# A change to a kernel

A Trainium2 kernel in raw Bass. Each change is traced through the code before it is run; then its result is given, and at the end why.

## The inputs

From the reference program:

~~~python
D_MODEL = 1024
BATCH = 1
SEQ = 512
DEPTH = 2
GRID_W = 64
CTX_LEN = 256
HEAD_DIM = 64
A_HEADS = 8
A_KV_HEADS = 2
B_HEADS = 8
WIN_R = 8
WIN_C = 16
C_HEADS = 4
C_DK = 128
C_DV = 128
CONV_K = 5
CHUNK = 64
Q_BLOCK = 128
D_FF = 4 * D_MODEL
N_BRANCH = 3
ROPE_BASE = 10000.0
EPS = 1e-6
A_Q = A_HEADS * HEAD_DIM
A_KV = A_KV_HEADS * HEAD_DIM
B_W = B_HEADS * HEAD_DIM
C_K = C_HEADS * C_DK
C_V = C_HEADS * C_DV
BRANCH_W = A_Q
IN_SPLITS = (A_Q, A_KV, A_KV, B_W, B_W, B_W, 2 * C_K + C_V, C_V, 2 * C_HEADS, 2 * C_HEADS, N_BRANCH * D_MODEL)
IN_OFFSETS = [int(o) for o in np.cumsum(IN_SPLITS)[:-1]]
N_IN = sum(IN_SPLITS)
F32 = jnp.float32
kernel_name = 'hybrid_dit_gqa_natten_gdelta'
_drawn_inputs = setup_inputs
def setup_inputs(seed: int = 0) -> dict:
    key = jax.random.key(seed)
    ks = jax.random.split(key, 24)
    def nrm(k, shape, scale):
        return scale * jax.random.normal(k, shape, F32)
    def gain(k, shape):
        return 1.0 + 0.02 * jax.random.normal(k, shape, F32)
    dt = jnp.exp(jax.random.uniform(ks[10], (DEPTH, 2, C_HEADS), F32, math.log(1e-3), math.log(1e-1)))
    return {
        'x': nrm(ks[0], (BATCH, SEQ, D_MODEL), 1.0),
        'c': nrm(ks[1], (BATCH, D_MODEL), 1.0),
        'ctx': nrm(ks[2], (BATCH, CTX_LEN, D_MODEL), 1.0),
        'c_ctx': nrm(ks[3], (D_MODEL,), 1.0),
        'w_mod': nrm(ks[4], (DEPTH, D_MODEL, 6 * D_MODEL), 0.5 * D_MODEL ** -0.5),
        'b_mod': nrm(ks[5], (DEPTH, 6 * D_MODEL), 0.01),
        'norm_mix': gain(ks[6], (DEPTH, D_MODEL)),
        'w_in': nrm(ks[7], (DEPTH, D_MODEL, N_IN), D_MODEL ** -0.5),
        'q_norm_a': gain(ks[8], (DEPTH, HEAD_DIM)),
        'k_norm_a': gain(ks[9], (DEPTH, HEAD_DIM)),
        'rpb_b': nrm(ks[11], (DEPTH, B_HEADS, 2 * WIN_R - 1, 2 * WIN_C - 1), 0.1),
        'conv_c': nrm(ks[12], (DEPTH, CONV_K, 2 * C_K + C_V), CONV_K ** -0.5),
        'a_log_c': jnp.log(jax.random.uniform(ks[13], (DEPTH, 2, C_HEADS), F32, 1.0, 16.0)),
        'dt_bias_c': dt + jnp.log(-jnp.expm1(-dt)),
        'o_norm_c': gain(ks[14], (DEPTH, C_DV)),
        'w_branch': nrm(ks[15], (DEPTH, N_BRANCH, BRANCH_W, D_MODEL), BRANCH_W ** -0.5),
        'w_out': nrm(ks[16], (DEPTH, D_MODEL, D_MODEL), D_MODEL ** -0.5),
        'norm_ffn': gain(ks[17], (DEPTH, D_MODEL)),
        'w_ffn1': nrm(ks[18], (DEPTH, D_MODEL, D_FF), D_MODEL ** -0.5),
        'w_ffn2': nrm(ks[19], (DEPTH, D_FF, D_MODEL), D_FF ** -0.5),
        'norm_final': gain(ks[20], (D_MODEL,)),
    }
def setup_inputs(seed=0):
    import zlib
    import numpy as np
    out = dict(_drawn_inputs(seed))
    spreads = {}
    factors = {'b_mod': 2.698,
     'norm_mix': 8.0,
     'q_norm_a': 8.0,
     'k_norm_a': 8.0,
     'rpb_b': 23.861,
     'o_norm_c': 8.0,
     'norm_ffn': 4.414,
     'norm_final': 8.768}
    for name, (base, spread) in spreads.items():
        noise = np.random.default_rng([zlib.crc32(name.encode()), seed]).standard_normal(out[name].shape)
        drawn = base * np.exp(spread * noise) if base else spread * noise
        out[name] = jnp.asarray(drawn.astype(out[name].dtype))
    for name, factor in factors.items():
        out[name] = (out[name] * factor).astype(out[name].dtype)
    return out
~~~

## The kernel

This version passes the check below. Parts that the changes do not touch are left out, as marked.

~~~python
from contextlib import ExitStack
import numpy as np
import concourse.bass as bass
from concourse import mybir
F32 = mybir.dt.float32
F32R = mybir.dt.float32r
ALU = mybir.AluOpType
ACT = mybir.ActivationFunctionType
AX = mybir.AxisListType
P = 128
D = 1024
KC = D // P
LAT, CTX = 512, 256
TOK = LAT + CTX
TT, LT = TOK // P, LAT // P
DEPTH = 2
GRID_W, ROWS = 64, LAT // 64
HD = 64
A_H, A_KV, B_H, C_H = 8, 2, 8, 4
WIN_R, WIN_C = 8, 16
# ... lines 21 to 24 left out
SCALE = HD ** -0.5
O_QA, O_KA, O_VA, O_QB, O_KB, O_VB, O_QKV, O_Z, O_BETA, O_A, O_GATE = (
    int(v) for v in np.cumsum([0, 512, 128, 128, 512, 512, 512, 1536, 512, 8, 8]))
# ... lines 28 to 35 stand in the diff
    c = np.zeros((P, C_N), np.float32)
    i = np.arange(P)
    same = (i[:, None] // 64) == (i[None, :] // 64)
    c[:, C_ID:C_ID + P] = np.eye(P)
    c[:, C_ONE:C_ONE + P] = 1
    c[:, C_BLK:C_BLK + P] = same
    for m in range(0, P, 2):
        c[m + 1, C_ROT + m] = -1
# ... lines 44 to 51 stand in the diff
    pos = np.where((pair < 16)[:, None], (t // GRID_W)[None, :], (t % GRID_W)[None, :]).astype(np.float32)
    ang = pos * freq[pair % 16][:, None]
    c[:, C_COS:C_COS + LAT] = np.cos(ang)
    c[:, C_SIN:C_SIN + LAT] = np.sin(ang)
    half = i // 64
    for pat, (q0, k0) in enumerate(((2, 1), (0, 0), (6, 4))):
        col = 8 * (q0 + half) + i % 8
        c0 = np.clip(col - WIN_C // 2, 0, GRID_W - WIN_C)
# ... lines 60 to 67 left out
    def mark(self, *key, by=1):
        self.n += by
        self.book[(self.name,) + key] = self.n
        return self.sem, by
    def at(self, *key):
        if self.book["final"]:
            return self.sem, self.book[(self.name,) + key]
        return self.sem, 1
def program(nc, a, out, x_store, skew, bias_rows, z_store, book):
    book["final"] = book.get("final", False)
    with ExitStack() as ctx:
        def sb(name, shape):
            return ctx.enter_context(nc.sbuf_tensor(name, shape, F32))
# ... lines 81 to 89 left out
        cst = sb("cst", [P, C_N])
# ... lines 91 to 99 left out
        R = sb("R", [P, RN])
# ... lines 101 to 108 left out
        def r(at, *shape):
            n = int(np.prod(shape))
            v = R[:, at:at + n]
            if len(shape) == 2:
                v = v.rearrange("p (a b) -> p a b", a=shape[0])
            if len(shape) == 3:
                v = v.rearrange("p (a b c) -> p a b c", a=shape[0], b=shape[1])
            return v
        ident, ones, blk, rot = (cst[:, c:c + P] for c in (C_ID, C_ONE, C_BLK, C_ROT))
        oC, oA, oB = r(0, 4, TOK), r(3072, 4, TOK), r(6144, 4, TOK)
        S0 = 9216
# ... lines 120 to 122 left out
        xT = r(XT0, KC, TOK)
        fin_T = r(0, KC, TOK)
# ... lines 125 to 132 stand in the diff
        csq, crr = r(U0 + 4096, 2, TOK), r(U0 + 6144, 2, TOK)
        vT4 = r(12288, 4, TOK)
        baT = r(9216, TOK)
        siluz, z_early = r(U0, 4, TOK), r(U0 + 9216, 4, TOK)
        osq = r(6144, TT, 512)
        bg = sb("bg", [P, TT, 16])
        gt = sb("gt", [P, TT, 8])
        gtmp = sb("gtmp", [P, TT, 8])
        gcs = sb("gcs", [P, TT, 32])
        gex = sb("gex", [P, TT, 4, 8])
        nbeta = sb("nbeta", [P, TT, 8])
# ... lines 144 to 157 left out
        mT = r(S0, KC, TOK)
        gsig = r(S0 + 6144, 2, TOK)
        prow = sb("prow", [P, P])
        craw_c = sb("craw_c", [P, 2, KC])
# ... lines 162 to 168 stand in the diff
        m_cum, m_strict, m_aq = ("UI", "LI"), ("LS", "US"), ("UI", "LI")
        def want_out(l, t):
            return l == 0 or t < LT
# ... lines 172 to 182 stand in the diff
        w_full = [ctx.enter_context(nc.semaphore(f"w_full{i}")) for i in range(NRAW)]
        params_in, cond_in, consts_in = sig("params_in"), sig("cond_in"), sig("consts_in")
# ... lines 185 to 189 left out
        act_done, dve_done, pool_done, pe_done = sig("act_done"), sig("dve_done"), sig("pool_done"), sig("pe_done")
        abc_in, out_done, skewed, z_saved, z_back = (sig(n) for n in ("abc_in", "out_done", "skewed", "z_saved", "z_back"))
# ... lines 192 to 194 left out
        def take(pe, *key):
            n = turn["n"]
            turn["n"] += 1
            book[("ps",) + key] = n
            if n >= 4:
                pe.wait_ge(ps_free[n % 4], 2 * (n // 4))
            return PS[n % 4]
        def full(*key):
            n = book.get(("ps",) + key, 0) if book["final"] else 0
            return ps_full[n % 4], n // 4 + 1
        def filled(*key):
            return ps_full[book[("ps",) + key] % 4], 1
        def pair(*key):
            return PS[book.get(("ps",) + key, 0) % 4]
        def free(*key, by=2):
            return ps_free[book.get(("ps",) + key, 0) % 4], by
        def read(*key):
            n = book.get(("ps",) + key, 0) if book["final"] else 0
            return ps_free[n % 4], 2 * (n // 4 + 1)
        def read_first(*key):
            sem, n = read(*key)
            return sem, n - 1
# ... lines 217 to 227 left out
        def cols(w, l, c0, n=P, r0=0, rn=KC):
# ... lines 229 to 301 left out
        def _(pe):
# ... lines 303 to 353 left out
            def attention(l):
# ... lines 355 to 357 left out
                for p in range(len(work) + 2):
                    if p < len(work):
# ... lines 360 to 379 left out
                        for c0, (n0, n1) in runs:
                            for u in range(2):
                                lo = HD * u
# ... lines 383 to 386 left out
                    if p >= 2:
# ... lines 388 to 400 left out
                        for b in range(nk):
                            for u in range(2):
                                c0 = HD * (hp // 2 if br == "A" else 2 * hp + u)
# ... lines 404 to 410 left out
                        last.then_inc(*pe_done.mark("O", l, p - 2))
                    if 1 <= p <= len(work):
                        br, hp, t = work[p - 1]
                        nk = key_tiles(br, t)
                        for u in range(2):
                            pe.wait_ge(*act_done.at("exp", l, p - 1, u))
                            for b in range(nk):
                                to = PS[2][:, 512 * u + P * b:512 * u + P * b + P] if b < 4 else \
                                    PS[3][:, 256 * u + P * (b - 4):256 * u + P * (b - 4) + P]
# ... lines 420 to 425 stand in the diff
                    pe.wait_ge(*act_done.at("sq", l, which, k))
                    for t0, t1 in ((0, LAT), (LAT, TOK))[:1 if ntok == LAT else 2]:
                        last = mm(ps[:, t0:t1], ones, sq_n[:, k % 2, t0:t1], start=(k == 0), stop=(k == KC - 1))
                    if k < KC - 1:
                        last.then_inc(*pe_done.mark("ss", l, which, k))
                last.then_inc(*filled("ss", l, which))
            pe.wait_ge(*consts_in.at())
            for l in range(DEPTH):
# ... lines 434 to 454 left out
                for p in range(15):
# ... lines 456 to 471 left out
                    if p == 4:
# ... lines 473 to 483 left out
                        last.then_inc(*filled("gc", l))
                    if p >= 3 and c_order[p - 3] < 8:
# ... lines 486 to 490 left out
                        last.then_inc(*filled("css", l, j))
                    if 5 <= p < 9:
                        turn_values(("ktok", l, p - 5), kT[:, p - 5, :], dve_done.at("l2", l, p - 1), ktok)
                    if 6 <= p < 10:
                        turn_values(("vtok", l, p - 6), vT4[:, p - 6, :], act_done.at("silu", l, p + 2), vtok)
                gate_project(l, 3)
# ... lines 497 to 547 stand in the diff
                            turned = mod_steps.get((s, i))
# ... lines 549 to 552 left out
                    for d in range(2):
                        pe.wait_ge(*pool_done.at("kbe", l, s, d))
# ... lines 555 to 594 stand in the diff
                for t in range(TT if l == 0 else LT):
                    pe.wait_ge(*dve_done.at("onrm", l))
                    ps = take(pe, "oT", l, t)
                    for h in range(C_H):
                        last = tr(ps[:, h * P:h * P + P], Otok[:, t, h * P:h * P + P], ident)
                    last.then_inc(*filled("oT", l, t))
# ... lines 601 to 732 left out
        def _(act):
            A = nc.scalar.activation
# ... lines 735 to 778 left out
            for l in range(DEPTH):
# ... lines 780 to 803 left out
                for p in range(15):
# ... lines 805 to 830 left out
                    if p >= 3 and c_order[p - 3] < 8:
                        j = c_order[p - 3]
                        act.wait_ge(*full("css", l, j))
                        if j not in (4, 5):
                            act.wait_ge(*dve_done.at("l2", l, c_order[c_order.index(j) - 2] if j > 5 or j in (2, 3) else 6 + j))
# ... lines 836 to 842 left out
                act.dma_start(z_store[:, :, 0:nt], z_early[:, :, 0:nt]).then_inc(*z_saved.mark(l, by=16))
                act.wait_ge(*read("gc", l))
                A(gex[:, :, 0, :], gcs[:, :, 0:8], ACT.Exp).then_inc(*act_done.mark("gex0", l))
                A(gex[:, :, 2:4, :].rearrange("p t a b -> p t (a b)"), gcs[:, :, 16:32], ACT.Exp)\
# ... lines 847 to 885 stand in the diff
                for j in range(6):
# ... lines 887 to 889 left out
                    A(qk[:, j, 0:n], pair("qk", l, j)[:, 0:n], ACT.Copy).then_inc(*free("qk", l, j))
# ... lines 891 to 896 left out
                A(vraw[:, 0, :], pair("vaT", l)[:, 0:TOK], ACT.Copy).then_inc(*free("vaT", l))
# ... lines 898 to 900 left out
                for j in range(6):
# ... lines 902 to 909 left out
                    for x in (2 * j, 2 * j + 1):
# ... lines 911 to 913 left out
                        if x < 8:
                            act.wait_ge(*full(name, l, m))
                            dst, sc = (qB, kB)[x // 4][:, m, :], (SCALE, 1.0)[x // 4]
# ... lines 917 to 972 left out
        def _(dve):
            V = nc.vector
# ... lines 975 to 1060 left out
            for l in range(DEPTH):
# ... lines 1062 to 1101 left out
                for p in range(15):
                    if p < 12:
# ... lines 1104 to 1107 left out
                        for q in range(CONV):
                            tap = pcol[:, R_CONV + 12 * q + j:R_CONV + 12 * q + j + 1]
                            if q == 0:
                                ins = V.tensor_scalar(cacc[:, j % 2, 0:W], craw[:, j % 2, 0:W], tap, None, ALU.mult)
                            else:
                                dve.wait_ge(*dve_done.at("tap", l, j, q - 1))
                                ins = V.scalar_tensor_tensor(out=cacc[:, j % 2, 0:W], in0=craw[:, j % 2, q:q + W],
# ... lines 1115 to 1120 left out
                        V.tensor_copy(gcs[:, :, :], pair("gc", l)[:, 0:32 * TT].rearrange("p (t n) -> p t n", t=TT))\
                            .then_inc(*free("gc", l))
                    if p >= 3 and c_order[p - 3] < 8:
# ... lines 1124 to 1128 left out
                        V.scalar_tensor_tensor(out=x, in0=x, scalar=float(P) ** -0.5 if j < 4 else 1.0,
                                               in1=crr[:, j % 2, :], op0=ALU.mult, op1=ALU.mult)\
                            .then_inc(*dve_done.mark("l2", l, j))
# ... lines 1132 to 1137 left out
                dve.wait_ge(*read("gc", l))
# ... lines 1139 to 1141 left out
                V.tensor_tensor(gex[:, :, 0, :], gex[:, :, 0, :], bg[:, :, 0:8], ALU.mult)\
                    .then_inc(*dve_done.mark("gb", l))
# ... lines 1144 to 1182 stand in the diff
                                modulation_columns(*turned)
                            turned = mod_steps.get((s, i))
                            if turned:
                                modulation(*turned)
# ... lines 1187 to 1208 stand in the diff
                to = TT if l == 0 else LT
                dve.wait_ge(*pool_done.at("osq", l))
                V.tensor_reduce(small[:, 0:4 * to], osq[:, 0:to, :].rearrange("p t (h n) -> p (t h) n", h=C_H), AX.X,
                                ALU.add).then_inc(*dve_done.mark("oss", l))
# ... lines 1213 to 1216 left out
                V.tensor_tensor(ov, ov, along(small[:, 32:32 + 4 * to]), ALU.mult).then_inc(*dve_done.mark("onrm", l))
# ... lines 1218 to 1302 left out
        def _(pool):
# ... lines 1304 to 1345 left out
            for l in range(DEPTH):
# ... lines 1347 to 1367 left out
                if l == 0:
                    for c in range(8):
                        pool.dma_start(skew[:, :, c, :, :].rearrange("l h k e -> (l h) k e"),
                                       a["rpb_b"][:, :, :, 7 - c:31 - c].rearrange("l h k e -> (l h) k e"))\
                            .then_inc(*skewed.mark("columns", by=16))
                    pool.wait_ge(*skewed.at("columns"))
                    for rr in range(8):
# ... lines 1375 to 1425 stand in the diff
                        if s == TT - 1:
# ... lines 1427 to 1433 stand in the diff
                    pool.wait_ge(*read("so", l, 2 * TT - 1, d))
                G.tensor_tensor(osq[:, 0:to, :], Otok[:, 0:to, :], Otok[:, 0:to, :], ALU.mult)\
                    .then_inc(*pool_done.mark("osq", l))
# ... lines 1437 to 1530 left out
~~~

## The check

Each version is built for the chip and then run in the instruction-level simulator with its race detector on. The run must end, and the outputs must be finite and agree with the reference within bounds. A version can fail by a data race, a semaphore race, a deadlock, NaN or inf, wrong values, a read of memory that it has not written, or a refusal by the build. The simulator fills memory that was never written with NaN and refuses most reads of bytes that still belong to an earlier tile. The race detector takes semaphore waits and drains, with what follows from them, as order. Queue order serves between TensorE's matmuls and transposes, except in the row-tile case below; on another engine it does not order a compute instruction's write after an earlier compute instruction's read, whatever the distance. It also counts as data races, when nothing orders them, two engines on one PSUM bank and 32-partition quadrant, reads included; two matmuls from different row tiles of one tiling mode into one bank and quadrant; and two Pool instructions in which different Q7 cores both read or both write the same 16 partitions, the cores being counted from each operand's start partition. A wait on an engine's compute instruction covers its earlier compute instructions. Most reads of SBUF or PSUM bytes last written under another tensor's name are refused, padding included.

## Change 1, to the kernel above

~~~diff
--- before.py
+++ after.py
@@ -28,8 +28,9 @@
 SLOT = KC * P
 NRAW, NSPL = 3, 3
 GF = 4
-C_ID, C_ONE, C_BLK, C_ROT, C_UI, C_LI, C_US, C_LS, C_COS, C_SIN, C_MASK = (
-    int(v) for v in np.cumsum([0, P, P, P, P, P, P, P, P, LAT, LAT]))
+HALF = P // 2
+C_ID, C_ONE, C_BLK, C_ROT, C_UI, C_LI, C_TRI, C_IDH, C_COS, C_SIN, C_MASK = (
+    int(v) for v in np.cumsum([0, P, P, P, P, P, P, 4 * HALF, HALF, LAT, LAT]))
 C_N = C_MASK + 3 * 32
 R_BMOD, R_MIX, R_FFN, R_CONV, R_ONORM, R_QN, R_KN, R_FIN = 0, 48, 56, 64, 124, 125, 126, 127
 def constants():
@@ -44,8 +45,10 @@
         c[m, C_ROT + m + 1] = 1
     c[:, C_UI:C_UI + P] = same & (i[:, None] <= i[None, :])
     c[:, C_LI:C_LI + P] = same & (i[:, None] >= i[None, :])
-    c[:, C_US:C_US + P] = same & (i[:, None] < i[None, :])
-    c[:, C_LS:C_LS + P] = same & (i[:, None] > i[None, :])
+    row, col = (i % HALF)[:, None], np.arange(HALF)[None, :]
+    for n, tri in enumerate((row <= col, row >= col, row < col, row > col)):
+        c[:, C_TRI + HALF * n:C_TRI + HALF * n + HALF] = tri
+    c[:, C_IDH:C_IDH + HALF] = row == col
     t = np.arange(LAT)
     freq = (10000.0 ** (-np.arange(0, HD // 2, 2, dtype=np.float32) / np.float32(HD // 2))).astype(np.float32)
     pair = (i % HD) // 2
@@ -125,8 +128,11 @@
         qT, kT = r(0, 4, TOK), r(3072, 4, TOK)
         ktok, vtok, Otok = r(6144, TT, 512), r(9216, TT, 512), r(12288, TT, 512)
         U0 = 15360
-        rbuf, ebuf, wbuf, pbuf, p2buf, tbuf, xbuf, aqbuf, qdbuf, vbbuf = (
-            [r(U0 + (2 * b + d) * 512, 4, P) for d in range(2)] for b in range(10))
+        qdbuf = [[r(U0 + 5120 * d + 512 * b, 2, 4, HALF) for d in range(2)] for b in range(2)]
+        kbuf, vnbuf, vbbuf = ([r(U0 + 5120 * d + at, 4, P) for d in range(2)] for at in (1024, 2048, 4608))
+        cdbuf = [r(U0 + 5120 * d + 1536, 2, 4, HALF) for d in range(2)]
+        rbuf, wbuf, pbuf, p2buf, tbuf, t2buf, xbuf, aqbuf = (
+            [r(U0 + 5120 * d + at, 4, HALF) for d in range(2)] for at in range(2560, 4608, 256))
         state = r(U0 + 10240, 2, 8, P)
         craw = r(U0, 2, TOK + 8)
         cacc = r(U0 + 2048, 2, TOK + 8)
@@ -162,7 +168,8 @@
         mrow = sb("mrow", [P, P])
         orec = mrow
         tiles = ([4, 5, 0, 1, 2, 3], [5, 4, 3, 2, 1, 0])
-        masks = {k: cst[:, c:c + P] for k, c in (("UI", C_UI), ("LI", C_LI), ("US", C_US), ("LS", C_LS))}
+        masks = {k: cst[:, C_TRI + HALF * n:C_TRI + HALF * n + HALF] for n, k in enumerate(("UI", "LI", "US", "LS"))}
+        ident_half = cst[:, C_IDH:C_IDH + HALF]
         NG = FF // P // GF
         later_mods = [(0, cb) for cb in range(4, 12)] + [(1, cb) for cb in range(12)]
         mod_steps = {(4 * n // 3 // 5, 4 * n // 3 % 5): m for n, m in enumerate(later_mods)}
@@ -172,11 +179,11 @@
         def flat(v):
             return v.rearrange("p a b -> p (a b)")
         def over_heads(v):
-            return v.unsqueeze(1).to_broadcast([P, C_H, P])
+            return v.unsqueeze(1).to_broadcast([P, C_H, HALF])
         def along(v, n=P):
             return v.unsqueeze(2).to_broadcast([v.shape[0], v.shape[1], n])
         def power(d, i):
-            one, two = (pbuf[d], tbuf[d]), (p2buf[d], rbuf[d])
+            one, two = (pbuf[d], tbuf[d]), (p2buf[d], t2buf[d])
             return (*one, *two) if i % 2 == 0 else (*two, *one)
         ps_full = [ctx.enter_context(nc.semaphore(f"ps_full{i}")) for i in range(4)]
         ps_free = [ctx.enter_context(nc.semaphore(f"ps_free{i}")) for i in range(4)]
@@ -420,6 +427,35 @@
                                 last = tr(to, prob[br][(p - 1) % 2][:, u, b * P:b * P + P], ident)
                             last.then_inc(*pe_done.mark("T", l, p - 1, u))
                 pe.wait_ge(*dve_done.at("o", l, len(work) - 1))
+            def halves(out, left, right):
+                for h in range(C_H):
+                    for lo in (0, HALF):
+                        last = mm(out[lo:lo + HALF, h * HALF:h * HALF + HALF], left[lo:lo + HALF, h, :],
+                                  right[lo:lo + HALF, h, :], start=True, stop=True)
+                return last
+            def delta_decays(l, s, d):
+                pe.wait_ge(*pool_done.at("R", l, s, d))
+                ps = take(pe, "bc", l, s, d)
+                rows = [flat(rbuf[d])[lo:lo + HALF, :] for lo in (0, HALF)]
+                for c, lo in enumerate((0, HALF)):
+                    mm(ps[:, 512 * c:512 * c + 256], ones[lo:lo + HALF, :], rows[c], start=True, stop=True)
+                for c, lo in enumerate((0, HALF)):
+                    last = mm(ps[lo:lo + HALF, 256:512], ones[lo:lo + HALF, 0:HALF], rows[c], start=True, stop=True)
+                last.then_inc(*filled("bc", l, s, d))
+            def key_products(ps, right, t):
+                for h in range(C_H):
+                    for lo in (0, HALF):
+                        c0 = t * P + lo
+                        last = mm(ps[lo:lo + HALF, h * HALF:h * HALF + HALF], kT[:, h, c0:c0 + HALF],
+                                  right[:, h, c0:c0 + HALF], start=True, stop=True)
+                return last
+            def delta_keys(l, s, d):
+                key_products(take(pe, "G", l, s, d), kT, tiles[d][s]).then_inc(*filled("G", l, s, d))
+            def delta_queries(l, s, d):
+                key_products(take(pe, "Q", l, s, d), qT, tiles[d][s]).then_inc(*filled("Q", l, s, d))
+            def delta_turned(l, s, d):
+                pe.wait_ge(*dve_done.at("A", l, s, d))
+                halves(take(pe, "AT", l, s, d), pbuf[d], over_heads(ident_half)).then_inc(*filled("AT", l, s, d))
             def norm(l, which, ntok):
                 ps = take(pe, "ss", l, which)
                 for k in range(KC):
@@ -497,51 +533,27 @@
                 pe.wait_ge(*read("ktok", l, 3))
                 for s in range(TT):
                     for d in range(2):
-                        t = tiles[d][s]
-                        pe.wait_ge(*pool_done.at("R", l, s, d))
-                        ps = take(pe, "bc", l, s, d)
-                        mm(ps[:, 0:512], ones, flat(rbuf[d]), start=True, stop=True).then_inc(*filled("bc", l, s, d))
-                        ps = take(pe, "G", l, s, d)
-                        for h in range(C_H):
-                            kk = kT[:, h, t * P:t * P + P]
-                            last = mm(ps[:, h * P:h * P + P], kk, kk, start=True, stop=True)
-                        last.then_inc(*filled("G", l, s, d))
+                        delta_decays(l, s, d)
+                        delta_keys(l, s, d)
                     for d in range(2):
-                        t = tiles[d][s]
-                        ps = take(pe, "Q", l, s, d)
-                        for h in range(C_H):
-                            last = mm(ps[:, h * P:h * P + P], kT[:, h, t * P:t * P + P], qT[:, h, t * P:t * P + P],
-                                      start=True, stop=True)
-                        last.then_inc(*filled("Q", l, s, d))
+                        delta_queries(l, s, d)
                     for d in range(2):
-                        pe.wait_ge(*dve_done.at("A", l, s, d))
-                        ps = take(pe, "AT", l, s, d)
-                        for h in range(C_H):
-                            last = tr(ps[:, h * P:h * P + P], pbuf[d][:, h, :], ident)
-                        last.then_inc(*filled("AT", l, s, d))
+                        delta_turned(l, s, d)
                     turned = None
                     for i in range(5):
                         for d in range(2):
                             src, srcT, dst, dstT = power(d, i)
                             pe.wait_ge(*(read("pw", l, s, d, i - 1) if i else read("AT", l, s, d)))
                             ps = take(pe, "pw", l, s, d, i)
-                            for h in range(C_H):
-                                last = mm(ps[:, h * P:h * P + P], srcT[:, h, :], src[:, h, :], start=True, stop=True)
+                            last = halves(ps, srcT, src)
+                            if i < 4:
+                                last = halves(ps[:, 512:768], src, srcT)
                             last.then_inc(*filled("pw", l, s, d, i))
                         for d in range(2):
                             src, srcT, dst, dstT = power(d, i)
-                            if i < 4:
-                                pe.wait_ge(*read_first("pw", l, s, d, i))
-                                for h in range(C_H):
-                                    last = tr(pair("pw", l, s, d, i)[:, 512 + h * P:512 + h * P + P], dst[:, h, :], ident)
-                                last.then_inc(*pe_done.mark("pwT", l, s, d, i))
-                            else:
-                                pe.wait_ge(*read("pw", l, s, d, i))
+                            pe.wait_ge(*read("pw", l, s, d, i))
                             pe.wait_ge(*(read("X", l, s, d, i - 1) if i else dve_done.at("X0", l, s, d)))
-                            ps = take(pe, "X", l, s, d, i)
-                            for h in range(C_H):
-                                last = mm(ps[:, h * P:h * P + P], dst[:, h, :], xbuf[d][:, h, :], start=True, stop=True)
-                            last.then_inc(*filled("X", l, s, d, i))
+                            halves(take(pe, "X", l, s, d, i), dst, xbuf[d]).then_inc(*filled("X", l, s, d, i))
                         if l == 0:
                             if turned:
                                 modulation_columns(*turned)
@@ -555,40 +567,55 @@
                         pe.wait_ge(*read("X", l, s, d, 4))
                         ps = take(pe, "kcd", l, s, d)
                         for h in range(C_H):
-                            last = mm(ps[:, h * P:h * P + P], wbuf[d][:, h, :], xbuf[d][:, h, :], start=True, stop=True)
+                            for c, lo in enumerate((0, HALF)):
+                                c0 = 512 * c + h * HALF
+                                last = mm(ps[:, c0:c0 + HALF], kbuf[d][lo:lo + HALF, h, :], xbuf[d][lo:lo + HALF, h, :],
+                                          start=True, stop=True)
                         last.then_inc(*filled("kcd", l, s, d))
                     for c in range(2):
+                        n = 2 * s + c
+                        S = state[:, n % 2, :, :]
+                        chunk = (c, 1 - c)
+                        at = [HALF * cc for cc in chunk]
                         for d in range(2):
-                            t, cc, n = tiles[d][s], (c if d == 0 else 1 - c), 2 * s + c
-                            lo, hi = 64 * cc, 64 * cc + 64
-                            S = state[:, n % 2, :, :]
                             if c == 0:
                                 pe.wait_ge(*read("kcd", l, s, d))
                                 pe.wait_ge(*pool_done.at("vb", l, s, d))
-                            pe.wait_ge(*(read("so", l, n - 1, d) if n else dve_done.at("S0", l)))
-                            ps = take(pe, "vn", l, n, d)
-                            for h in range(C_H):
-                                o = ps[:, h * P:h * P + P]
-                                mm(o, ebuf[d][:, h, :], S[:, 4 * d + h, :], start=True, stop=False)
-                                last = mm(o, xbuf[d][:, h, :], vbbuf[d][:, h, :], start=False, stop=True)
-                            last.then_inc(*filled("vn", l, n, d))
+                            pe.wait_ge(*(read_first("so", l, n - 1, d) if n else dve_done.at("S0", l)))
+                        new = [take(pe, "vn", l, n, d) for d in range(2)]
+                        for h in range(C_H):
+                            o = [new[d][at[d]:at[d] + HALF, h * P:h * P + P] for d in range(2)]
+                            for d in range(2):
+                                mm(o[d], cdbuf[d][:, chunk[d], h, :], S[:, 4 * d + h, :], start=True, stop=False)
+                            for d in range(2):
+                                ins = mm(o[d], xbuf[d][at[d]:at[d] + HALF, h, :], vbbuf[d][at[d]:at[d] + HALF, h, :],
+                                         start=False, stop=True)
+                                if h == C_H - 1:
+                                    ins.then_inc(*filled("vn", l, n, d))
                         for d in range(2):
-                            t, cc, n = tiles[d][s], (c if d == 0 else 1 - c), 2 * s + c
-                            lo, hi = 64 * cc, 64 * cc + 64
-                            S = state[:, n % 2, :, :]
                             pe.wait_ge(*read("vn", l, n, d))
                             pe.wait_ge(*pool_done.at("kd", l, s, d))
-                            pe.wait_ge(*pool_done.at("AQ", l, s, d))
-                            ps = take(pe, "so", l, n, d)
+                        so = [take(pe, "so", l, n, d) for d in range(2)]
+                        out_wanted = want_out(l, tiles[0][s])
+                        for h in range(C_H):
+                            for d in range(2):
+                                ins = mm(so[d][:, h * P:h * P + P], kbuf[d][at[d]:at[d] + HALF, h, :],
+                                         vnbuf[d][at[d]:at[d] + HALF, h, :], start=True, stop=True)
+                                if h == C_H - 1:
+                                    ins.then_inc(*(pe_done.mark("S", l, n, d, 0) if out_wanted else filled("so", l, n, d)))
+                        if out_wanted:
+                            for d in range(2):
+                                pe.wait_ge(*pool_done.at("AQ", l, s, d))
+                                pe.wait_ge(*pool_done.at("qd", l, s, d))
                             for h in range(C_H):
-                                vn = tbuf[d][lo:hi, h, :]
-                                last = mm(ps[:, h * P:h * P + P], pbuf[d][lo:hi, h, :], vn, start=True, stop=True)
-                            if want_out(l, t):
-                                for h in range(C_H):
-                                    o = ps[:, 512 + h * P:512 + h * P + P]
-                                    mm(o, qdbuf[d][:, h, :], S[:, 4 * d + h, :], start=True, stop=False)
-                                    last = mm(o, aqbuf[d][:, h, :], tbuf[d][:, h, :], start=False, stop=True)
-                            last.then_inc(*filled("so", l, n, d))
+                                o = [so[d][at[d]:at[d] + HALF, 512 + h * P:512 + h * P + P] for d in range(2)]
+                                for d in range(2):
+                                    mm(o[d], qdbuf[s % 2][d][:, chunk[d], h, :], S[:, 4 * d + h, :], start=True, stop=False)
+                                for d in range(2):
+                                    ins = mm(o[d], aqbuf[d][at[d]:at[d] + HALF, h, :], vnbuf[d][at[d]:at[d] + HALF, h, :],
+                                             start=False, stop=True)
+                                    if h == C_H - 1:
+                                        ins.then_inc(*filled("so", l, n, d))
                 for m in range(4):
                     project(("qk", l, m), weights(pe, l, "qa", m), TOK if l == 0 else LAT)
                     slot_read(l, "qa", m, "qk", l, m)
@@ -847,39 +874,46 @@
                     .then_inc(*act_done.mark("gex2", l))
                 act.wait_ge(*dve_done.at("gdiff", l))
                 A(gex[:, :, 1, :], gtmp[:, :, :], ACT.Exp).then_inc(*act_done.mark("gex1", l))
+                def delta_decays(l, s, d):
+                    act.wait_ge(*read_first("bc", l, s, d))
+                    A(flat(wbuf[d]), flat(wbuf[d]), ACT.Abs).then_inc(*act_done.mark("abs", l, s, d))
+                    act.wait_ge(*act_done.at("abs", l, s, d))
+                    A(flat(wbuf[d]), flat(wbuf[d]), ACT.Exp, scale=-1.0).then_inc(*act_done.mark("W", l, s, d))
+                    A(qdbuf[s % 2][d].rearrange("p c h n -> p c (h n)"),
+                      pair("bc", l, s, d)[:, :].rearrange("p (c n) -> p c n", c=2)[:, :, 0:256], ACT.Exp)\
+                        .then_inc(*free("bc", l, s, d, by=1))
+                def delta_queries(l, s, d):
+                    if s == 0:
+                        act.wait_ge(*z_saved.at(l))
+                    act.wait_ge(*full("Q", l, s, d))
+                    A(flat(aqbuf[d]), pair("Q", l, s, d)[:, 0:256], ACT.Copy).then_inc(*free("Q", l, s, d))
+                def delta_turned(l, s, d):
+                    act.wait_ge(*full("AT", l, s, d))
+                    A(flat(tbuf[d]), pair("AT", l, s, d)[:, 0:256], ACT.Copy).then_inc(*free("AT", l, s, d))
                 for s in range(TT):
                     for d in range(2):
-                        act.wait_ge(*full("bc", l, s, d))
-                        if s:
-                            act.wait_ge(*full("vn", l, 2 * s - 1, d))
-                        A(flat(ebuf[d]), pair("bc", l, s, d)[:, 0:512], ACT.Exp).then_inc(*free("bc", l, s, d, by=1))
-                        act.wait_ge(*read("bc", l, s, d))
-                        A(flat(wbuf[d]), flat(wbuf[d]), ACT.Abs).then_inc(*act_done.mark("abs", l, s, d))
-                        act.wait_ge(*act_done.at("abs", l, s, d))
-                        A(flat(wbuf[d]), flat(wbuf[d]), ACT.Exp, scale=-1.0).then_inc(*act_done.mark("W", l, s, d))
+                        delta_decays(l, s, d)
                     for d in range(2):
-                        act.wait_ge(*full("Q", l, s, d))
-                        A(flat(aqbuf[d]), pair("Q", l, s, d)[:, 0:512], ACT.Copy).then_inc(*free("Q", l, s, d))
+                        delta_queries(l, s, d)
                     for d in range(2):
-                        act.wait_ge(*full("AT", l, s, d))
-                        A(flat(tbuf[d]), pair("AT", l, s, d)[:, 0:512], ACT.Copy).then_inc(*free("AT", l, s, d))
+                        delta_turned(l, s, d)
                     for i in range(5):
                         for d in range(2):
                             act.wait_ge(*full("pw", l, s, d, i))
                             if i == 0:
                                 act.wait_ge(*dve_done.at("A", l, s, d))
-                            A(flat(power(d, i)[2]), pair("pw", l, s, d, i)[:, 0:512], ACT.Copy)\
+                            A(flat(power(d, i)[2]), pair("pw", l, s, d, i)[:, 0:256], ACT.Copy)\
                                 .then_inc(*free("pw", l, s, d, i, by=1 if i < 4 else 2))
                     for d in range(2):
                         act.wait_ge(*full("kcd", l, s, d))
-                        act.wait_ge(*pool_done.at("qd", l, s, d))
-                        A(flat(ebuf[d]), pair("kcd", l, s, d)[:, 0:512], ACT.Copy, scale=-1.0)\
+                        A(cdbuf[d].rearrange("p c h n -> p c (h n)"),
+                          pair("kcd", l, s, d)[:, :].rearrange("p (c n) -> p c n", c=2)[:, :, 0:256], ACT.Copy, scale=-1.0)\
                             .then_inc(*free("kcd", l, s, d))
                     for c in range(2):
                         for d in range(2):
                             n, lo = 2 * s + c, 64 * (c if d == 0 else 1 - c)
                             act.wait_ge(*full("vn", l, n, d))
-                            A(flat(tbuf[d])[lo:lo + 64, :], pair("vn", l, n, d)[lo:lo + 64, 0:512], ACT.Copy)\
+                            A(flat(vnbuf[d])[lo:lo + 64, :], pair("vn", l, n, d)[lo:lo + 64, 0:512], ACT.Copy)\
                                 .then_inc(*free("vn", l, n, d))
                             if s == TT - 1 and 2 * c + d < 3:
                                 high(l, "qa", 2 * c + d, ahead=0)
@@ -1144,39 +1178,43 @@
                 dve.wait_ge(*z_saved.at(l))
                 V.memset(state[:, 0, :, :], 0.0).then_inc(*dve_done.mark("S0", l))
                 seen = set()
+                def delta_decays(l, s, d):
+                    dve.wait_ge(*full("bc", l, s, d))
+                    if s:
+                        dve.wait_ge(*pool_done.at("QW", l, s - 1, d))
+                    V.tensor_tensor(wbuf[d], pair("bc", l, s, d)[:, 256:512].rearrange("p (h n) -> p h n", h=C_H),
+                                    along(gcs[:, tiles[d][s], 4 * d:4 * d + 4], HALF), ALU.subtract)\
+                        .then_inc(*free("bc", l, s, d, by=1))
+                def delta_keys(l, s, d):
+                    dve.wait_ge(*act_done.at("W", l, s, d))
+                    dve.wait_ge(*full("G", l, s, d))
+                    V.tensor_tensor(flat(pbuf[d]), pair("G", l, s, d)[:, 0:256], flat(wbuf[d]), ALU.mult)\
+                        .then_inc(*free("G", l, s, d))
+                    dve.wait_ge(*read("G", l, s, d))
+                    dve.wait_ge(*pool_done.at("MB", l, s, d))
+                    V.tensor_tensor(pbuf[d], pbuf[d], p2buf[d], ALU.mult).then_inc(*dve_done.mark("A", l, s, d))
+                def delta_turned(l, s, d):
+                    dve.wait_ge(*read("AT", l, s, d))
+                    if s:
+                        dve.wait_ge(*full("vn", l, 2 * s - 1, d))
+                    V.tensor_tensor(xbuf[d], tbuf[d], over_heads(ident_half), ALU.add)\
+                        .then_inc(*dve_done.mark("X0", l, s, d))
                 for s in range(TT):
                     turned = None
                     for d in range(2):
-                        t = tiles[d][s]
-                        dve.wait_ge(*read_first("bc", l, s, d))
-                        if s:
-                            dve.wait_ge(*full("kcd", l, s - 1, d))
-                        V.tensor_tensor(wbuf[d], pair("bc", l, s, d)[:, 0:512].rearrange("p (h n) -> p h n", h=C_H),
-                                        along(gcs[:, t, 4 * d:4 * d + 4]), ALU.subtract)\
-                            .then_inc(*free("bc", l, s, d, by=1))
+                        delta_decays(l, s, d)
                     for d in range(2):
-                        t = tiles[d][s]
-                        dve.wait_ge(*act_done.at("W", l, s, d))
-                        dve.wait_ge(*full("G", l, s, d))
-                        if s:
-                            dve.wait_ge(*full("so", l, 2 * s - 1, d))
-                        ps = pair("G", l, s, d)
-                        V.tensor_tensor(flat(pbuf[d]), ps[:, 0:512], flat(wbuf[d]), ALU.mult)\
-                            .then_inc(*free("G", l, s, d))
-                        dve.wait_ge(*read("G", l, s, d))
-                        dve.wait_ge(*pool_done.at("MB", l, s, d))
-                        V.tensor_tensor(pbuf[d], pbuf[d], p2buf[d], ALU.mult).then_inc(*dve_done.mark("A", l, s, d))
+                        delta_keys(l, s, d)
                     for d in range(2):
-                        dve.wait_ge(*read("AT", l, s, d))
-                        V.tensor_tensor(xbuf[d], tbuf[d], over_heads(ident), ALU.add).then_inc(*dve_done.mark("X0", l, s, d))
+                        delta_turned(l, s, d)
                     for i in range(5):
                         for d in range(2):
                             if i < 4:
-                                dve.wait_ge(*pe_done.at("pwT", l, s, d, i))
-                                V.tensor_copy(flat(power(d, i)[3]), pair("pw", l, s, d, i)[:, 512:1024])\
+                                dve.wait_ge(*full("pw", l, s, d, i))
+                                V.tensor_copy(flat(power(d, i)[3]), pair("pw", l, s, d, i)[:, 512:768])\
                                     .then_inc(*free("pw", l, s, d, i, by=1))
                             dve.wait_ge(*full("X", l, s, d, i))
-                            V.tensor_tensor(flat(xbuf[d]), pair("X", l, s, d, i)[:, 0:512], flat(xbuf[d]), ALU.add)\
+                            V.tensor_tensor(flat(xbuf[d]), pair("X", l, s, d, i)[:, 0:256], flat(xbuf[d]), ALU.add)\
                                 .then_inc(*free("X", l, s, d, i))
                         if l == 0:
                             if turned:
@@ -1187,22 +1225,25 @@
                     if turned:
                         modulation_columns(*turned)
                     for c in range(2):
+                        n = 2 * s + c
+                        out_wanted = want_out(l, tiles[0][s])
                         for d in range(2):
-                            t, cc, n = tiles[d][s], (c if d == 0 else 1 - c), 2 * s + c
-                            lo = 64 * cc
-                            ps = pair("so", l, n, d)
-                            dve.wait_ge(*full("so", l, n, d))
-                            if want_out(l, t):
-                                o = Otok[lo:lo + 64, t, :]
-                                if (t, cc) in seen:
-                                    V.tensor_tensor(o, ps[lo:lo + 64, 512:1024], o, ALU.add).then_inc(*free("so", l, n, d, by=1))
-                                else:
-                                    V.tensor_copy(o, ps[lo:lo + 64, 512:1024]).then_inc(*free("so", l, n, d, by=1))
-                                seen.add((t, cc))
+                            dve.wait_ge(*(pe_done.at("S", l, n, d, 0) if out_wanted else full("so", l, n, d)))
                             dve.wait_ge(*pool_done.at("Sdec", l, n, d))
                             S1 = state[:, (n + 1) % 2, 4 * d:4 * d + 4, :].rearrange("p a b -> p (a b)")
-                            V.tensor_tensor(S1, ps[:, 0:512], S1, ALU.add)\
-                                .then_inc(*free("so", l, n, d, by=1 if want_out(l, t) else 2))
+                            V.tensor_tensor(S1, pair("so", l, n, d)[:, 0:512], S1, ALU.add)\
+                                .then_inc(*free("so", l, n, d, by=1 if out_wanted else 2))
+                        for d in range(2):
+                            t, cc = tiles[d][s], (c if d == 0 else 1 - c)
+                            if out_wanted:
+                                lo = 64 * cc
+                                o, new = Otok[lo:lo + 64, t, :], pair("so", l, n, d)[lo:lo + 64, 512:1024]
+                                dve.wait_ge(*full("so", l, n, d))
+                                if (t, cc) in seen:
+                                    V.tensor_tensor(o, new, o, ALU.add).then_inc(*free("so", l, n, d, by=1))
+                                else:
+                                    V.tensor_copy(o, new).then_inc(*free("so", l, n, d, by=1))
+                                seen.add((t, cc))
                 if l == 0:
                     for ll, w in ((0, 1), (1, 0), (1, 1)):
                         norm_gain(ll, w)
@@ -1375,51 +1416,65 @@
                         pool.dma_start(bias_rows[:, :, 8 * rr:8 * rr + 8, :, :].rearrange("l h c k e -> (l h) c (k e)"),
                                        skew[:, :, :, 7 - rr:15 - rr, :].rearrange("l h c k e -> (l h) c (k e)"))\
                             .then_inc(*skewed.mark("rows", by=16))
+                def delta_masks(l, s, d):
+                    t = tiles[d][s]
+                    if s == 0:
+                        pool.wait_ge(*read("gc", l))
+                        pool.wait_ge(*dve_done.at("nbeta", l))
+                        pool.wait_ge(*dve_done.at("l2", l, 3))
+                    if s:
+                        pool.wait_ge(*full("bc", l, s - 1, d))
+                    G.tensor_tensor(rbuf[d], over_heads(masks[m_cum[d]]), along(gt[:, t, 4 * d:4 * d + 4], HALF), ALU.mult)\
+                        .then_inc(*pool_done.mark("R", l, s, d))
+                    if s:
+                        pool.wait_ge(*full("X", l, s - 1, d, 4))
+                    G.tensor_tensor(p2buf[d], over_heads(masks[m_strict[d]]), along(nbeta[:, t, 4 * d:4 * d + 4], HALF),
+                                    ALU.mult).then_inc(*pool_done.mark("MB", l, s, d))
+                def delta_queries(l, s, d):
+                    t = tiles[d][s]
+                    pool.wait_ge(*read("bc", l, s, d))
+                    G.tensor_tensor(qdbuf[s % 2][d], qT[:, :, t * P:t * P + P].rearrange("p h (c n) -> p c h n", c=2),
+                                    qdbuf[s % 2][d], ALU.mult).then_inc(*pool_done.mark("qd", l, s, d))
+                    pool.wait_ge(*read("Q", l, s, d))
+                    pool.wait_ge(*act_done.at("W", l, s, d))
+                    G.tensor_tensor(aqbuf[d], aqbuf[d], wbuf[d], ALU.mult).then_inc(*pool_done.mark("QW", l, s, d))
+                    pool.wait_ge(*pool_done.at("QW", l, s, d))
+                    G.tensor_tensor(aqbuf[d], aqbuf[d], over_heads(masks[m_aq[d]]), ALU.mult)\
+                        .then_inc(*pool_done.mark("AQ", l, s, d))
+                def delta_keys(l, s, d):
+                    t = tiles[d][s]
+                    if s == 0:
+                        pool.wait_ge(*read("vtok", l, 3))
+                        pool.wait_ge(*read("ktok", l, 3))
+                        pool.wait_ge(*dve_done.at("gb", l))
+                        pool.wait_ge(*z_saved.at(l))
+                    if s:
+                        pool.wait_ge(*full("so", l, 2 * s - 1, d))
+                    G.tensor_tensor(kbuf[d], ktok[:, t, :].rearrange("p (h n) -> p h n", h=C_H),
+                                    along(gex[:, t, 0, 4 * d:4 * d + 4]), ALU.mult)\
+                        .then_inc(*pool_done.mark("kbe", l, s, d))
+                    G.tensor_tensor(vbbuf[d], vtok[:, t, :].rearrange("p (h n) -> p h n", h=C_H),
+                                    along(bg[:, t, 4 * d:4 * d + 4]), ALU.mult).then_inc(*pool_done.mark("vb", l, s, d))
                 for s in range(TT):
                     for d in range(2):
-                        t = tiles[d][s]
-                        if s == 0:
-                            pool.wait_ge(*read("gc", l))
-                            pool.wait_ge(*dve_done.at("nbeta", l))
-                            pool.wait_ge(*dve_done.at("l2", l, 3))
-                            pool.wait_ge(*read("vtok", l, 3))
-                            pool.wait_ge(*read("ktok", l, 3))
-                        if s:
-                            pool.wait_ge(*full("so", l, 2 * s - 1, d))
-                        G.tensor_tensor(rbuf[d], over_heads(masks[m_cum[d]]), along(gt[:, t, 4 * d:4 * d + 4]), ALU.mult)\
-                            .then_inc(*pool_done.mark("R", l, s, d))
-                        G.tensor_tensor(p2buf[d], over_heads(masks[m_strict[d]]), along(nbeta[:, t, 4 * d:4 * d + 4]),
-                                        ALU.mult).then_inc(*pool_done.mark("MB", l, s, d))
-                        if s == 0:
-                            pool.wait_ge(*z_saved.at(l))
-                        G.tensor_tensor(vbbuf[d], vtok[:, t, :].rearrange("p (h n) -> p h n", h=C_H),
-                                        along(bg[:, t, 4 * d:4 * d + 4]), ALU.mult).then_inc(*pool_done.mark("vb", l, s, d))
+                        delta_masks(l, s, d)
+                    for d in range(2):
+                        delta_queries(l, s, d)
+                    for d in range(2):
+                        delta_keys(l, s, d)
                     for d in range(2):
                         t = tiles[d][s]
-                        pool.wait_ge(*read("bc", l, s, d))
-                        G.tensor_tensor(qdbuf[d], qT[:, :, t * P:t * P + P], ebuf[d], ALU.mult)\
-                            .then_inc(*pool_done.mark("qd", l, s, d))
-                        pool.wait_ge(*read("Q", l, s, d))
-                        G.tensor_tensor(aqbuf[d], aqbuf[d], wbuf[d], ALU.mult).then_inc(*pool_done.mark("QW", l, s, d))
-                        pool.wait_ge(*pool_done.at("QW", l, s, d))
-                        G.tensor_tensor(aqbuf[d], aqbuf[d], over_heads(masks[m_aq[d]]), ALU.mult)\
-                            .then_inc(*pool_done.mark("AQ", l, s, d))
-                        pool.wait_ge(*read("G", l, s, d))
-                        pool.wait_ge(*dve_done.at("gb", l))
-                        G.tensor_tensor(wbuf[d], ktok[:, t, :].rearrange("p (h n) -> p h n", h=C_H),
-                                        along(gex[:, t, 0, 4 * d:4 * d + 4]), ALU.mult)\
-                            .then_inc(*pool_done.mark("kbe", l, s, d))
-                    for d in range(2):
-                        t = tiles[d][s]
-                        pool.wait_ge(*full("pw", l, s, d, 4))
+                        pool.wait_ge(*full("kcd", l, s, d))
                         pool.wait_ge(*act_done.at("gex1", l))
-                        G.tensor_tensor(pbuf[d], ktok[:, t, :].rearrange("p (h n) -> p h n", h=C_H),
+                        G.tensor_tensor(kbuf[d], ktok[:, t, :].rearrange("p (h n) -> p h n", h=C_H),
                                         along(gex[:, t, 1, 4 * d:4 * d + 4]), ALU.mult)\
                             .then_inc(*pool_done.mark("kd", l, s, d))
                     for c in range(2):
                         for d in range(2):
                             t, cc, n = tiles[d][s], (c if d == 0 else 1 - c), 2 * s + c
-                            pool.wait_ge(*(read("so", l, n - 1, d) if n else dve_done.at("S0", l)))
+                            if n:
+                                pool.wait_ge(*full("so", l, n - 1, d))
+                            pool.wait_ge(*(read_first("so", l, n - 1, d) if n else dve_done.at("S0", l)))
                             G.tensor_tensor(state[:, (n + 1) % 2, 4 * d:4 * d + 4, :], state[:, n % 2, 4 * d:4 * d + 4, :],
                                             along(gex[:, t, 2 + cc, 4 * d:4 * d + 4]), ALU.mult)\
                                 .then_inc(*pool_done.mark("Sdec", l, n, d))
@@ -1427,7 +1482,7 @@
                             for i in ((0,), (1, 2))[c]:
                                 split(l, "qa", i)
                 for d in range(2):
-                    pool.wait_ge(*full("vn", l, 2 * TT - 1, d))
+                    pool.wait_ge(*full("so", l, 2 * TT - 1, d))
                 pool.dma_start(siluz[:, :, 0:nt], z_store[:, :, 0:nt]).then_inc(*z_back.mark(l, by=16))
                 to = TT if l == 0 else LT
                 for d in range(2):
~~~

### Trace

1. The diff, hunk by hunk.
- Constants: `C_US`, `C_LS` give way to `C_TRI` (4×64 columns) and `C_IDH` (64 columns); `cst` grows by 64 columns.
- `R` views from `U0`: per direction a block of 5120 floats holding `qdbuf[0..1]`, `kbuf`, `cdbuf`, `vnbuf`, eight [4, 64] buffers, and `vbbuf`.
- `masks`, `ident_half` and `over_heads` become 64 wide; `power` uses `t2buf`.
- PE: new `halves`, `delta_decays`, `key_products`; "pw" now fills both banks of its pair before one `filled`; "pwT" is removed; "kcd", "vn" and "so" are rewritten; new mark `pe_done "S"`.
- ACT: "bc" is read second, into `qdbuf`; the "Q", "AT" and "pw" copies shrink to 256 columns; new targets `cdbuf`, `vnbuf`.
- DVE: "bc" is read first; the "pw" copy waits on `full`; the state add comes before the `Otok` update.
- Pool: split into `delta_masks`, `delta_queries`, `delta_keys`; `kbuf` takes "kbe" and "kd"; changed waits for "Sdec" and for the `siluz` DMA.

2. Layout. For d = 0, offsets from `U0`:
- `qdbuf` 0..1024, `kbuf` 1024..1536, `cdbuf` 1536..2048, `vnbuf` 2048..2560.
- `range(2560, 4608, 256)` gives eight starts for eight names, 256 floats each.
- `vbbuf` 4608..5120.

d = 1 ends at 10240, where `state` begins. The views are disjoint, and all lie under the name `R`. The constant list has eleven names and eleven cumsum entries, and the four `tri` blocks fill 256 columns.

3. Banks. A pair `PS[n]` is addressed as `[:, 0:1024]` in fp32. Columns 0..511 are one 2 KiB bank (bank A) and columns 512..1023 are the next (bank B).

4. `halves`. For h = 0, the matmul with lo = 0 contracts rows 0..63 and writes partitions 0..63, columns 0..63. The matmul with lo = 64 contracts rows 64..127 and writes partitions 64..127. These are two row tiles in one bank. Do they share a quadrant? The first writes quadrants 0–1 and the second writes 2–3, so the check's bank-and-quadrant rule is not met. Every matmul has `start=True, stop=True`, so clearing written-bits harms no open group. `key_products` contracts all 128 rows with two column tiles, so it has no second row tile.

5. PE `delta_decays`.
- c = 0: rows 0..63, output 128 partitions, bank A columns 0..255.
- c = 1: rows 64..127, output 128 partitions, bank B columns 512..767. The row tile differs, and so does the bank.
- Third matmul: rows 0..63, output `ps[0:64, 256:512]`, bank A quadrants 0–1, the same row tile as the first.
- Fourth matmul: rows 64..127, output `ps[64:128, 256:512]`, bank A quadrants 2–3.

The first matmul also wrote bank A quadrants 2–3, from rows 0..63, with no wait between the two. Is this the row-tile conflict? The check counts only "different row tiles of one tiling mode". The first matmul has a 64×128 tile (`ones[lo:lo + HALF, :]`) and the fourth a 64×64 tile (`ones[lo:lo + HALF, 0:HALF]`). The shapes differ, so it turns on how the detector defines the mode. The Trainium skill, PSUM page, says that different row tiles cannot use one bank at the same time and that software must order them. This remains a possible data race at l = 0, s = 0, d = 0.

6. Readers of "bc". DVE waits on `full("bc")`, reads bank A columns 256..511, and frees by 1. ACT waits on `read_first("bc")`, which is 2·(n//4+1) − 1, so it runs after DVE. It then reads columns 0..255 and 512..767 and frees by 1. The two increments are ordered and total 2. All read columns were written in step 5.

ACT's write of `qdbuf` at s = 0 covers U0..U0+512. `z_early` starts at U0+9216 and does not overlap it. For d = 1, `aqbuf` at 5120+4352 = 9472 does overlap it, and `act.wait_ge(*z_saved.at(l))` stands before that copy. DVE's `xbuf[1]` at 9216 follows `dve.wait_ge(*z_saved.at(l))`.

7. Readers of "pw", i < 4. PE increments `filled("pw")` once, after `halves(ps[:, 512:768], src, srcT)`. ACT reads bank A and DVE reads bank B, so there is no collision. Each frees by 1 with no order between them. Which waits see the value? `read("pw")` and `take` both wait for the even value, and the `read_first("pw")` wait was removed together with "pwT". Only both increments reach 2·(n//4+1), so no wait is ambiguous.

ACT's write of `p2buf` at i = 0 follows `dve_done "A"`. The `tbuf` write at i = 1 follows "X0" through PE's wait at i = 0.

8. "kcd". c = 0 uses rows 0..63 into bank A, and c = 1 uses rows 64..127 into bank B, so each bank sees one row tile. Pool overwrites `kbuf` for "kd" after `full("kcd")`.

9. "vn". d = 0 and d = 1 take consecutive turns and so use different pairs. Per h, the first matmul contracts 128 rows with `start=True`; the second contracts 64 rows at `at[d]` into the same output. Each group closes before the next `start` in its bank. Within one pair only one 64-row tile occurs.

10. "so", l = 0, s = 0, c = 0. `want_out(0, 4)` is true. PE writes the state product `so[d][:, h*P:h*P+P]` into bank A and marks `pe_done "S"` at h = 3. DVE waits on "S" and "Sdec", then reads `pair("so")[:, 0:512]`, bank A. Meanwhile PE writes `512 + h*P`, bank B, so the banks differ. DVE frees by 1, then waits on `full("so")`, reads bank B and frees by 1. Both increments come from DVE, which the Trainium skill, PSUM page, gives as a strict FIFO queue, so `read_first("so")` is the state add.

For l = 1, s = 0, t = 4: no output is wanted and the free is by 2. `read_first` then waits for an odd value that the semaphore jumps past. One increment meets that wait, so it is not ambiguous. `tiles[0][s]` and `tiles[1][s]` agree on `t < LT` for every s.

11. Reuse across s.
- ACT's write of `vnbuf` at n follows `full("vn", n)`, which PE issues after the "so" matmuls of n−1.
- `cdbuf` follows `full("kcd", s)`.
- `aqbuf` follows `full("Q", s)`, later on PE than "so" of s−1.
- DVE's `wbuf` write waits on "QW" of s−1. Its own read in "G" of s−1 was waited on by `read("G")`.
- The removed wait `full("so", 2s−1)` before the `pbuf` write: PE last read `pbuf` in the "pw"/"X" steps of s−1, which `full("G", s)` covers.
- Pool's `p2buf` write waits on `full("X", s−1, d, 4)`. DVE's read in "A" is covered through PE's "AT" wait.
- Pool's `kbuf` for "kbe" waits on `full("so", 2s−1)`.

12. `Otok` read-modify-write: tile 4, half 0, is written at n = 0 (d = 0) and added to at n = 3 (d = 1). The write at n = 0 gives the second free. `take` of that pair on PE waits for it before later fills, and DVE waits on those fills.

Within one s, the two directions never share a tile: the pairs are (4,5), (5,4), (0,3), (1,2), (2,1), (3,0).

13. Pool's first writes at s = 0. `rbuf[0]` lies at U0+2560, inside `cacc` (U0+2048..3600). `delta_masks` no longer waits on `read("vtok", l, 3)` or `read("ktok", l, 3)` before it; it keeps "gc", "nbeta" and `"l2", l, 3`. `rbuf[1]` at U0+7680 touches the end of `crr` (6144..7680) only at its boundary, and `p2buf[0]` at 3328 lies in `cacc`. Whether `"l2", l, 3` follows ACT's last "silu" read of `cacc` depends on `c_order`, and those lines are left out.

14. Values. With 64×64 blocks, `halves(ps, pbuf, ident_half)` gives the transpose per block. `halves(…, src, srcT)` gives srcᵀ·srcᵀ, the transpose of the square. `qdbuf` and `cdbuf` are indexed by `chunk[d]`, matching `at[d]`. The algebra is unchanged.

15. Weighing. No deadlock, value or layout fault follows from the printed lines. The open item met on every schedule is step 5. Rows 0..63 and rows 64..127 both write bank A, quadrants 2–3, of the first "bc" pair, with only queue order between them, and the check says queue order does not serve across row tiles. No line closes it; only the differing column width of the tiles could exempt it. The removed Pool waits of step 13 point to the same kind of failure. The forecast is a data race.

Verdict before the run: it fails with a data race (chance of passing: 42 in 100).

### Result

The version passed the check. It also gave the right result on a Trainium2 chip.

## Why change 1 passed

A near version failed with a data race:

~~~text
PsumBankConflict: PSUM bank conflict (core 0): DVE READ(ps0) and the earlier Activation READ(ps0) both use PSUM bank 0, partitions 0-31, and nothing orders them: the earlier instruction is Activation instruction #125 and engine DVE is only synchronized with Activation instructions through #122.
Prior Instruction I-22618 : ACT Activation wait:S[ps_full0]>=14 out=[dt.float32@R_set+15360:[[27648, 128], [1, 512]]] in=[dt.float32@ps0_set:[[1024, 128], [512, 2], [1, 256]], 0, 1, 0] func=ActivationFunctionType.Exp  update:S[ps_free0]++1
[cut]
~~~

From that version to this one:

~~~diff
--- before.py
+++ after.py
@@ -876,12 +876,11 @@
                 A(gex[:, :, 1, :], gtmp[:, :, :], ACT.Exp).then_inc(*act_done.mark("gex1", l))
                 def delta_decays(l, s, d):
-                    act.wait_ge(*full("bc", l, s, d))
+                    act.wait_ge(*read_first("bc", l, s, d))
+                    A(flat(wbuf[d]), flat(wbuf[d]), ACT.Abs).then_inc(*act_done.mark("abs", l, s, d))
+                    act.wait_ge(*act_done.at("abs", l, s, d))
+                    A(flat(wbuf[d]), flat(wbuf[d]), ACT.Exp, scale=-1.0).then_inc(*act_done.mark("W", l, s, d))
                     A(qdbuf[s % 2][d].rearrange("p c h n -> p c (h n)"),
                       pair("bc", l, s, d)[:, :].rearrange("p (c n) -> p c n", c=2)[:, :, 0:256], ACT.Exp)\
                         .then_inc(*free("bc", l, s, d, by=1))
-                    act.wait_ge(*read("bc", l, s, d))
-                    A(flat(wbuf[d]), flat(wbuf[d]), ACT.Abs).then_inc(*act_done.mark("abs", l, s, d))
-                    act.wait_ge(*act_done.at("abs", l, s, d))
-                    A(flat(wbuf[d]), flat(wbuf[d]), ACT.Exp, scale=-1.0).then_inc(*act_done.mark("W", l, s, d))
                 def delta_queries(l, s, d):
                     if s == 0:
~~~

The most exposed place is the "bc" pair. PE now packs two results into its first bank. Columns 0..255 are read by ACT through `[:, :, 0:256]`, and columns 256..511 are read by DVE through `[:, 256:512]`. The columns are disjoint, but the Trainium skill, PSUM page, states that two engines on one bank and 32-partition quadrant collide, reads against reads included, whatever the columns.

The line that keeps it right is `act.wait_ge(*read_first("bc", l, s, d))`. DVE waits on `full("bc")`, reads, and frees by 1; only then does ACT start.

In the near version ACT waited on `full("bc", l, s, d)`, so nothing held it behind DVE. The message shows this: the Exp carries `wait:S[ps_full0]>=14`, reads ps0 with `[512, 2], [1, 256]`, and shares bank 0, partitions 0-31, with an unordered DVE read. The message does not print that DVE instruction; it is likely the subtract into `wbuf[d]`. The kernel before the change was protected in the opposite order, by `dve.wait_ge(*read_first("bc", l, s, d))`.

On PE, the check's row-tile rule covers one tiling mode only. The 64×128 matmuls put their two row tiles in different banks, and the 64×64 ones put theirs in different quadrants. The pairing across modes was not flagged. The Trainium skill quotes AWS that different row tiles cannot use one bank at the same time, naming no mode, and reports a measured collision within one mode only; the one chip run was right.

The trace in hindsight. Step 15 went wrong in taking step 5 for a conflict "met on every schedule"; its later words, "only the differing column width of the tiles could exempt it", were true and named the way out. Step 5 had both shapes right, `ones[lo:lo + HALF, :]` against `ones[lo:lo + HALF, 0:HALF]`, and quoted the qualifier "of one tiling mode". Step 15 then assumed, without checking, that both shapes count as one mode. Sorting the four matmuls by shape would have shown each same-shape pair in different banks or quadrants, leaving the rule unmet.

Step 15 also leaned on step 13, which had stopped at lines left out and showed no race. Step 13 places its buffers correctly: `rbuf[1]` starts at U0+7680, where the two `crr` rows, together 1536 floats from U0+6144, have just ended, and `cacc`, which spans 1552 floats to U0+3600, was its only open overlap. The passing version has both places, and neither was flagged. Step 6 closed the real risk correctly.

To carry over. When a change packs results for ScalarE and VectorE into one PSUM bank, check that one reader waits on the other's completion, even at disjoint columns. Before forecasting a row-tile conflict under this check, group the matmuls by tile shape and compare bank and quadrant within each group.
